# A change to a kernel

A Trainium2 kernel in Tile. Each change is traced through the code before it is run; then its result is given, and at the end why.

## The inputs

From the reference program:

~~~python
D_MODEL = 1024
BATCH = 1
SEQ = 512
DEPTH = 4
CHUNK = 64
QBLOCK = 128
ROPE_THETA = 10000.0
NORM_EPS = 1e-6
N_MIXERS = 3
A_HEADS = 8
A_QK_DIM = 64
A_V_DIM = 2 * A_QK_DIM
A_WIDTH = A_HEADS * A_V_DIM
A_QK_WIDTH = A_HEADS * 2 * A_QK_DIM
A_IN = 2 * A_QK_WIDTH + A_WIDTH + A_WIDTH
B_WIDTH = D_MODEL
B_CONV = 31
B_IN = 3 * B_WIDTH
C_HEADS = 8
C_NOPE = 128
C_ROPE = 64
C_QK = C_NOPE + C_ROPE
C_V = 128
C_Q_LORA = 256
C_KV_LORA = 128
C_WIDTH = C_HEADS * C_V
C_IN = C_Q_LORA + C_KV_LORA + C_ROPE + C_WIDTH
N_A = (DEPTH + 2) // 3
N_B = (DEPTH + 1) // 3
N_C = DEPTH // 3
DEPTH_2 = 2
GRID_W = 64
CTX_LEN = 256
N_EVEN = (DEPTH_2 + 1) // 2
N_ODD = DEPTH_2 // 2
EPS = 1e-6
CHUNK_2 = 128
D_A = D_MODEL
A_GROUPS = 8
A_GROUP_DIM = D_A // A_GROUPS
D_B = D_MODEL
HYENA_ORDER = 2
SHORT_CONV = 3
FILTER_EMB = 33
FILTER_BANDS = (FILTER_EMB - 1) // 2
FILTER_HIDDEN = 64
DECAY_TARGET = 1e-2
FAST_DECAY_PCT = 0.3
SLOW_DECAY_PCT = 1.5
HEAD_DIM = 128
N_HEADS = D_MODEL // HEAD_DIM
def setup_inputs(seed=0):
    out = dict(first_inputs(seed))
    for name, value in second_inputs(seed + 1).items():
        if name != "x":
            out[name + "_2"] = value
    return out
def setup_inputs(seed=0):
    import zlib
    import numpy as np
    out = dict(_drawn_inputs(seed))
    spreads = {}
    factors = {'b_b_in': 3.141,
     'b_conv_b': 2.937,
     'b_ln_b': 4.838,
     'c_norm_g': 4.516,
     'c_cq_norm_g': 7.579,
     'c_ckv_norm_g': 4.888,
     'c_q_norm_g': 6.356,
     'c_k_norm_g': 6.575,
     'gmlp_ln_g_2': 3.204,
     'gmlp_ln_b_2': 3.15,
     'gmlp_b_s_2': 193.39}
    for name, (base, spread) in spreads.items():
        noise = np.random.default_rng([zlib.crc32(name.encode()), seed]).standard_normal(out[name].shape)
        drawn = base * np.exp(spread * noise) if base else spread * noise
        out[name] = __import__('jax').numpy.asarray(drawn.astype(out[name].dtype))
    for name, factor in factors.items():
        out[name] = (out[name] * factor).astype(out[name].dtype)
    return out
~~~

## The kernel

This version passes the check below. Parts that the changes do not touch are left out, as marked.

~~~python
import math
from contextlib import ExitStack
from itertools import chain
import numpy as np
import concourse.bass as bass
import concourse.tile as tile
from concourse import mybir
from concourse.masks import make_identity
F32 = mybir.dt.float32
F32R = mybir.dt.float32r
BF16 = mybir.dt.bfloat16
AF = mybir.ActivationFunctionType
ALU = mybir.AluOpType
AX = mybir.AxisListType
PSUM = bass.MemoryType.PSUM
DRAM = bass.MemoryType.DRAM
P = 128
EPS = 1e-6
def f(ap):
    return ap.bitcast(F32)
class Ctx:
    pass
def setup(es, tc, A, index):
# ... lines 24 to 26 left out
    k.const = es.enter_context(tc.tile_pool(name="const", bufs=1))
    k.dram = es.enter_context(tc.tile_pool(name="dram", bufs=1, space=DRAM))
    k.psp = es.enter_context(tc.tile_pool(name="psp", bufs=1, space=PSUM))
    k.ident = k.const.tile([P, P], F32, name="ident")
# ... lines 31 to 48 left out
        for n, space in self.pools.items():
# ... lines 50 to 59 left out
def ps(k, tag, bufs=1, pool=None):
    return (pool or k.lps).tile([P, 512], F32, tag=tag, name=tag, bufs=bufs)
# ... lines 62 to 67 left out
def st(k, w=8, tag="st"):
    return k.st.tile([P, w], F32, tag=tag, name=tag, bufs=16)
# ... lines 70 to 72 left out
def split(k, H, L, src, act=True):
    nc = k.nc
    if act:
        nc.scalar.activation(out=H, in_=src, func=AF.Copy)
    else:
        nc.vector.tensor_copy(out=H, in_=src)
    nc.vector.tensor_tensor(out=L, in0=src, in1=f(H), op=ALU.subtract)
def wload(k, ap, n, nk, raws=None):
    nc = k.nc
    per = max(1, 1024 // n)
    out = []
    for k0 in range(0, nk, per):
# ... lines 85 to 90 left out
        H = k.wsp.tile([P, kk * n], F32R, tag="wh", name="wh", bufs=k.w_bufs)
        L = k.wsp.tile([P, kk * n], F32R, tag="wl", name="wl", bufs=k.w_bufs)
# ... lines 93 to 100 left out
    for i, ((sh, sl), (mh, ml)) in enumerate(terms):
# ... lines 102 to 104 left out
class Tr:
    def __init__(self, k, nk=8, n=512, pool=None, tag="T", bufs=None, per=4):
        self.pool, self.tag, self.bufs = pool or k.tpool, tag, bufs or k.t_bufs
        self.nk, self.n, self.per = nk, n, per
        self.p = [None] * (-(-nk // per))
    def piece(self, i):
        if self.p[i] is None:
            w = min(self.per, self.nk - self.per * i)
            self.p[i] = tuple(self.pool.tile([P, w, self.n], F32R, tag=self.tag, name=self.tag + c, bufs=self.bufs)
                              for c in "hl")
        return self.p[i]
    def at(self, kk, lo=0, n=None):
        h, l = self.piece(kk // self.per)
        n = self.n - lo if n is None else n
        return h[:, kk % self.per, lo:lo + n], l[:, kk % self.per, lo:lo + n]
def power(k, ss, w, mult, add, tag="st"):
# ... lines 121 to 130 left out
def norm_T(k, xm, g, T, m, b=None):
# ... lines 132 to 134 left out
    sl = slice(m * P, (m + 1) * P)
# ... lines 136 to 141 left out
    for hf in range(2):
# ... lines 143 to 146 left out
        H, L = T.piece(hf)
        t3 = t.rearrange("p (q t) -> p q t", q=4)
# ... lines 149 to 156 left out
        else:
            w3 = s2(k).rearrange("p (q t) -> p q t", q=4)
            for q in range(4):
# ... lines 160 to 163 left out
                else:
                    nc.scalar.activation(out=w3[:, q], in_=t3[:, q], func=AF.Identity, scale=g[:, c:c + 1],
                                         bias=b[:, c:c + 1])
# ... lines 167 to 173 left out
    for _ in add_out_steps(*a, **kw):
        pass
def add_out_steps(k, W, T, nk=8, x=None, nt=4, gate=None, after=None, order=None, off=0, lag=2):
# ... lines 177 to 207 left out
    for _ in turns(*gens):
# ... lines 209 to 225 left out
def prep(i):
# ... lines 227 to 229 left out
    def addvec(name, v, s=0):
        c = col(v)
        index[name] = (s, off[s], c.shape[1])
        vecs[s].append(c)
        off[s] += c.shape[1]
    A["x"] = np.ascontiguousarray(i["x"][0].reshape(4, 128, 1024))
    for j in range(2):
        w = i["a_w_in"][j]
        gs = []
        for u in range(4):
            gs.append([(256 * u, 256 * u + 256), (1024 + 256 * u, 1280 + 256 * u)])
            gs.append([(2048 + 256 * u, 2304 + 256 * u), (3072 + 256 * u, 3328 + 256 * u)])
# ... lines 242 to 248 left out
    A["rope"] = np.ascontiguousarray(np.stack([c, s]).reshape(2, 4, 128, 32).transpose(2, 0, 1, 3))
# ... lines 250 to 273 left out
def second(i, A, addvec):
# ... lines 275 to 278 left out
    for l in range(2):
# ... lines 280 to 286 left out
        for p in range(6):
            A[f"f_dn_{l}_{p}"] = grps(dn[max(0, 512 * p - 256):512 * p + 256], [[(0, 512)], [(512, 1024)]])
# ... lines 289 to 305 left out
    w3 = i["hyena_f_w3"][0].reshape(64, 2, 2, 4, 256).transpose(2, 3, 0, 1, 4).reshape(8, 64, 512)
    A["h_w3"] = np.ascontiguousarray(np.concatenate([w3, w3], 1))
# ... lines 308 to 326 left out
def hyena_consts(n, A):
# ... lines 328 to 342 left out
    for nm, m in (("c", mc), ("s", ms)):
        A[f"h_m{nm}_{n}"] = np.ascontiguousarray(m.reshape(n // 128, 128, n // 2).transpose(1, 0, 2).astype(f32))
# ... lines 345 to 349 left out
    cm = np.cos(th) - sg * np.sin(th)
    fw = np.stack([cp, cm], 1).reshape(n // 2, 2 * n)
    A[f"h_f_{n}"] = np.ascontiguousarray(fw.reshape(n // 256, 128, 2 * n).transpose(1, 0, 2).astype(f32))
    iv = np.stack([cp.T, cm.T], 1).reshape(n, n)
# ... lines 354 to 359 stand in the diff
    nc.sync.dma_start(out=rows, in_=A["a_qk_g"][j:j + 1, :].broadcast_to([P, 128]))
    C = k.lay.tile([P, 4, 2, 64], F32, tag="a_C", name="a_C", bufs=1)
    S = k.lay.tile([P, 4, 2, 64], F32, tag="a_S", name="a_S", bufs=1)
    rope = k.rope
    for t in range(2):
        for hf in range(2):
            cs = slice(32 * hf, 32 * hf + 32)
            ot = slice(32 - 32 * hf, 64 - 32 * hf)
            gown = rows[:, 64 * t + 32 * hf:64 * t + 32 * hf + 32].unsqueeze(1).to_broadcast([P, 4, 32])
            goth = rows[:, 64 * t + 32 - 32 * hf:64 * t + 64 - 32 * hf].unsqueeze(1).to_broadcast([P, 4, 32])
            nc.vector.tensor_tensor(out=C[:, :, t, cs], in0=rope[:, 0, :, :], in1=gown, op=ALU.mult)
            nc.vector.scalar_tensor_tensor(out=S[:, :, t, cs], in0=rope[:, 1, :, :], scalar=(-1.0 if hf == 0 else 1.0),
                                           in1=goth, op0=ALU.mult, op1=ALU.mult)
    return C, S
def a_lambda(k, j, lam_init):
# ... lines 375 to 380 left out
    nc.vector.tensor_reduce(out=s[:, 0:2], in_=pr, axis=AX.X, op=ALU.add)
    nc.scalar.activation(out=s[:, 0:2], in_=s[:, 0:2], func=AF.Exp)
    nc.vector.scalar_tensor_tensor(out=s[:, 2:3], in0=s[:, 1:2], scalar=-lam_init, in1=s[:, 0:1],
                                   op0=ALU.add, op1=ALU.subtract)
    return s[:, 2:3]
def layer_a(k, j, lam_init, T, after, w0=None):
    nc, A = k.nc, k.A
    C, S = a_tables(k, j)
    nlam = a_lambda(k, j, lam_init)
    subg = k.lay.tile([P, 1], F32, tag="a_subg", name="a_subg", bufs=1)
    nc.vector.tensor_scalar(out=subg, in0=vec(k, f"a_sub_{j}"), scalar1=0.5 * (1.0 - lam_init), scalar2=None,
# ... lines 392 to 402 stand in the diff
            t2 = s2(k)
            nc.scalar.activation(out=t2, in_=p, func=AF.Square)
            ss = st(k, 8)
            nc.vector.tensor_reduce(out=ss, in_=t2.rearrange("p (h d) -> p h d", h=8), axis=AX.X, op=ALU.add)
            r = power(k, ss, 8, 1.0 / 64, EPS)
            qn = s2(k)
            nc.vector.tensor_tensor(
                out=qn.rearrange("p (h d) -> p h d", h=8), in0=p.rearrange("p (h d) -> p h d", h=8),
                in1=r.unsqueeze(2).to_broadcast([P, 8, 64]), op=ALU.mult)
            q4 = qn.rearrange("p (t h d) -> p t h d", t=2, h=4)
# ... lines 413 to 416 left out
                                        in1=S[:, m, :, a:a + 32].unsqueeze(2).to_broadcast([P, 2, 4, 32]), op=ALU.mult)
            nc.vector.tensor_tensor(out=q4, in0=q4, in1=C[:, m].unsqueeze(2).to_broadcast([P, 2, 4, 64]), op=ALU.mult)
            nc.vector.tensor_tensor(out=qn, in0=qn, in1=t2, op=ALU.add)
            tr = tps(k)
# ... lines 421 to 427 stand in the diff
            p = tok_mm(k, T, m, w)
            nc.scalar.activation(out=v[:, m, :], in_=p[:, 0:256], func=AF.Copy)
            th = s2(k, 256)
            nc.scalar.activation(out=th, in_=p[:, 256:512], func=AF.Tanh, scale=0.5)
            nc.vector.scalar_tensor_tensor(out=ga[:, m, :], in0=th, scalar=1.0, in1=p[:, 256:512],
                                           op0=ALU.add, op1=ALU.mult)
# ... lines 434 to 440 stand in the diff
            t = ps(k, "tq")
            for b in range(i + 1):
                nc.tensor.transpose(out=t[:, b * P:(b + 1) * P], in_=e[:, 1, b * P:(b + 1) * P], identity=k.ident)
            wT = sa(k)
            nc.scalar.activation(out=wT[:, 0:n], in_=t[:, 0:n], func=AF.Copy)
# ... lines 446 to 450 left out
            ss = st(k, tag="sta", w= 2)
            for h in range(2):
                sq = sa(k, 128, "sa1")
                nc.scalar.activation(out=sq, in_=o[:, h * P:(h + 1) * P], func=AF.Square, accum_out=ss[:, h:h + 1])
            r = power(k, ss, 2, 1.0 / 128, EPS, "sta")
            og = sa(k, 256, "sa2")
            for h in range(2):
                nc.vector.scalar_tensor_tensor(out=og[:, h * P:(h + 1) * P], in0=o[:, h * P:(h + 1) * P],
                                               scalar=r[:, h:h + 1], in1=ga[:, i, h * P:(h + 1) * P],
                                               op0=ALU.mult, op1=ALU.mult)
            late.append(lambda: turn(og))
        def turn(og):
            t = ps(k, "tq")
            for h in range(2):
                nc.tensor.transpose(out=t[:, h * P:(h + 1) * P], in_=og[:, h * P:(h + 1) * P], identity=k.ident)
            H, L = O.piece(u // 2)
            a = 2 * (u % 2)
            Hs, Ls = H[:, a:a + 2, i * P:n], L[:, a:a + 2, i * P:n]
            t3 = t[:, 0:256].rearrange("p (h t) -> p h t", h=2)
            nc.scalar.activation(out=Hs, in_=t3, func=AF.Copy, scale=subg)
# ... lines 471 to 488 stand in the diff
            nc.vector.tensor_tensor(out=c1, in0=rz[:, 1:2], in1=nlam, op=ALU.mult)
            nc.vector.tensor_scalar(out=e[:, 0, 0:n], in0=e[:, 0, 0:n], scalar1=rz[:, 0:1], scalar2=None, op0=ALU.mult)
            nc.vector.scalar_tensor_tensor(out=e[:, 1, 0:n], in0=e[:, 1, 0:n], scalar=c1, in1=e[:, 0, 0:n],
                                           op0=ALU.mult, op1=ALU.add)
            late.flush()
            late.append(lambda h=h, e=e: mix(h, e))
# ... lines 495 to 507 left out
def layer_b(k, T, after, side):
# ... lines 509 to 520 left out
    tok = [k.tpool.tile([P, 2, 1024], F32, tag="T", name="b_tok", bufs=k.t_bufs) for _ in range(2)]
    gate = [k.tpool.tile([P, 4, 512], F32, tag="T", name="b_gate", bufs=k.t_bufs) for _ in range(2)]
    def beside(n):
        for _ in range(n):
            next(side, None)
    def chan(w, off, pb=2):
        p = mmps(k)
        mm3(k, p, [(cut(w[kk], off, P), T.at(kk)) for kk in range(8)])
        return p
    def conv(cs, us):
        acc = [[k.lay.tile([P, 512], F32, tag=t + str(c % 2), name=t, bufs=n) for t, n in (("b_a", 2), ("b_p", 1))]
               for c in cs]
        for t in range(31):
            for c, u, (av, ap) in zip(cs, us, acc):
# ... lines 535 to 541 left out
                else:
                    q = k.lay.tile([P, 512], F32, tag=f"b_m{c % 2}", name="b_m", bufs=4) if t else ap
                    nc.scalar.activation(out=q, in_=uk, func=AF.Copy, scale=w)
# ... lines 545 to 549 left out
    def turn(cs, accs):
        for c, acc in zip(cs, accs):
            t = ps(k, "bt", 2)
            for m in range(4):
                nc.tensor.transpose(out=t[:, m * P:(m + 1) * P], in_=acc[:, m * P:(m + 1) * P], identity=k.ident)
            for m2 in range(2):
                nc.scalar.activation(out=tok[m2][:, :, c * P:(c + 1) * P],
                                     in_=t[:, 256 * m2:256 * m2 + 256].rearrange("p (m q) -> p m q", m=2), func=AF.Copy)
    last = None
    ws = [wload(k, A["b_in"][c], 256, 8) for c in range(2)]
    for cu in range(4):
        us = []
        for c in (2 * cu, 2 * cu + 1):
# ... lines 563 to 565 left out
            nc.scalar.activation(out=th, in_=b, func=AF.Tanh, scale=0.5, bias=hb[:, 8 + c:9 + c])
            a = chan(w, 0)
            ab = s2(k)
            nc.scalar.activation(out=ab, in_=a, func=AF.Identity, bias=bin_[:, c:c + 1])
# ... lines 570 to 572 left out
            us.append(u)
            ws.append(wload(k, A["b_in"][c + 2], 256, 8))
# ... lines 575 to 578 left out
    for g in range(4):
        w = ws.pop(0) if ws else wload(k, A["b_in"][8 + g], 256, 8)
        for c2 in range(2):
# ... lines 582 to 584 left out
            nc.scalar.activation(out=th, in_=p, func=AF.Tanh, scale=0.5, bias=hb[:, 16 + c:17 + c])
            gb = s2(k)
            nc.scalar.activation(out=gb, in_=p, func=AF.Identity, scale=0.25, bias=qb[:, 16 + c:17 + c])
# ... lines 588 to 590 left out
    for m in range(4):
        tm = tok[m // 2][:, m % 2]
        s6 = k.lay.tile([P, 2, 6], F32, tag="b_s6", name="b_s6", bufs=2)
        mv = st(k, 2)
# ... lines 595 to 598 left out
        nc.vector.tensor_scalar(out=tm, in0=tm, scalar1=mv[:, 0:1], scalar2=r, op0=ALU.subtract, op1=ALU.mult)
    for _ in side:
        pass
    O = Tr(k)
    for c in range(8):
        t = ps(k, "bt", 2)
        for m in range(4):
            nc.tensor.transpose(out=t[:, m * P:(m + 1) * P], in_=tok[m // 2][:, m % 2, c * P:(c + 1) * P],
                                identity=k.ident)
        th = s2(k)
        nc.scalar.activation(out=th, in_=t, func=AF.Tanh, scale=hgb[:, 0, c:c + 1], bias=hgb[:, 1, c:c + 1])
        z = s2(k)
        nc.scalar.activation(out=z, in_=t, func=AF.Identity, scale=lg[:, c:c + 1], bias=lb[:, c:c + 1])
        nc.vector.scalar_tensor_tensor(out=z, in0=th, scalar=1.0, in1=z, op0=ALU.add, op1=ALU.mult)
        nc.gpsimd.tensor_tensor(out=z, in0=z, in1=gate[c // 4][:, c % 4], op=ALU.mult)
        H, L = O.at(c)
        split(k, H, L, z)
    add_out(k, A["b_out"], O, after=after)
def layer_c(k, T, after):
    nc, A = k.nc, k.A
    sc = 192.0 ** -0.5
# ... lines 620 to 623 left out
    for t in range(2):
        for hf in range(2):
            a, b = 32 * hf, 32 - 32 * hf
            nc.vector.tensor_tensor(out=C[:, t, :, a:a + 32], in0=k.rope[:, 0],
                                    in1=rows[:, t, a:a + 32].unsqueeze(1).to_broadcast([P, 4, 32]), op=ALU.mult)
            nc.vector.scalar_tensor_tensor(out=S[:, t, :, a:a + 32], in0=k.rope[:, 1],
                                           scalar=(-1.0 if hf == 0 else 1.0),
                                           in1=rows[:, t, b:b + 32].unsqueeze(1).to_broadcast([P, 4, 32]),
                                           op0=ALU.mult, op1=ALU.mult)
    half = k.lay.tile([P, 1], F32, tag="c_half", name="c_half")
    nc.vector.memset(half, 0.5)
    gl = k.lay.tile([P, 3], F32, tag="c_gl", name="c_gl")
# ... lines 636 to 643 stand in the diff
            a, b = 32 * hf, 32 - 32 * hf
            nc.vector.tensor_tensor(out=out[:, :, a:a + 32], in0=x[:, :, b:b + 32],
                                    in1=S[:, t, m, a:a + 32].unsqueeze(1).to_broadcast([P, nh, 32]), op=ALU.mult)
        t1 = k.lay.tile([P, nh, 64], F32, tag="c_t1", name="c_t1", bufs=2)
        nc.vector.tensor_tensor(out=t1, in0=x, in1=C[:, t, m].unsqueeze(1).to_broadcast([P, nh, 64]), op=ALU.mult)
        nc.vector.tensor_tensor(out=out, in0=out, in1=t1, op=ALU.add)
    lp = Late()
    def turn_c(m, cn, kr):
        t = tps(k)
        for q in range(3):
# ... lines 654 to 665 stand in the diff
        lp.flush()
        ss = st(k, 3)
        sq = s2(k)
        for i, (a, n) in enumerate(((0, 256), (256, 128), (384, 64))):
            nc.scalar.activation(out=sq[:, a:a + n], in_=p[:, a:a + n], func=AF.Square, scale=n ** -0.5,
                                 accum_out=ss[:, i:i + 1])
        r = power(k, ss, 3, 1.0, EPS)
        cn = s2(k)
        for i, (a, n) in enumerate(((0, 256), (256, 128), (384, 64))):
# ... lines 675 to 677 left out
        rope(kr[:, 0:1], cn[:, 384:448].unsqueeze(1), 1, m, 1)
        nc.vector.tensor_copy(out=kr[:, 1], in_=kr[:, 0])
        lp.append(lambda m=m, cn=cn, kr=kr: turn_c(m, cn, kr))
    lp.flush()
    O = Tr(k)
    units = {}
    def gates(g):
        w = wload(k, A["c_in1"][g], 256, 8)
        for m in range(4):
            p = tok_mm(k, T, m, w)
            th = s2(k, 256)
            nc.scalar.activation(out=th, in_=p[:, 0:256], func=AF.Tanh, scale=0.5)
            nc.vector.scalar_tensor_tensor(out=ga[m // 2][:, m % 2, 256 * g:256 * g + 256], in0=th, scalar=1.0,
                                           in1=p[:, 0:256], op0=ALU.add, op1=ALU.mult)
# ... lines 692 to 709 stand in the diff
                nc.tensor.transpose(out=t[:, h * P:(h + 1) * P], in_=kn[:, h * P:(h + 1) * P], identity=k.ident)
            nc.scalar.activation(out=kT[:, :, m * P:(m + 1) * P], in_=t[:, 0:256].rearrange("p (h t) -> p h t", h=2), func=AF.Copy,
                                 scale=kg)
        w = wload(k, A["c_uq"][u], 384, 2)
        for m in range(4):
            p = tok_mm(k, cT, m, w)
            lp.flush()
            sq = s2(k)
            nc.scalar.activation(out=sq[:, 0:384], in_=p[:, 0:384], func=AF.Square)
            ss = st(k, 4)
            nc.vector.tensor_reduce(out=ss[:, 0:2], in_=sq[:, 0:256].rearrange("p (h d) -> p h d", h=2), axis=AX.X,
                                    op=ALU.add)
            nc.vector.tensor_reduce(out=ss[:, 2:4], in_=sq[:, 256:384].rearrange("p (h d) -> p h d", h=2), axis=AX.X,
# ... lines 723 to 725 left out
            qn = s2(k)
            for h in range(2):
                nc.vector.tensor_scalar(out=qn[:, h * P:(h + 1) * P], in0=p[:, h * P:(h + 1) * P],
                                        scalar1=r[:, h:h + 1], scalar2=None, op0=ALU.mult)
# ... lines 730 to 737 stand in the diff
            p = tok_mm(k, cT, m, w, off=2)
            lp.flush()
            sl = slice(m * P, (m + 1) * P)
            nc.scalar.activation(out=v[:, m, :], in_=p[:, 256:512], func=AF.Copy)
            ss = st(k, 2)
            sq = s2(k)
            for h in range(2):
                nc.scalar.activation(out=sq[:, h * P:(h + 1) * P], in_=p[:, h * P:(h + 1) * P], func=AF.Square,
                                     accum_out=ss[:, h:h + 1])
# ... lines 747 to 751 left out
            lp.append(lambda m=m, kn=kn: turn_k(m, kn))
            yield
    late = Late()
    def attn(u, i):
        qT, qrT, kT, v = units[u]
        n = (i + 1) * P
        o = ps(k, "o")
        sm = st(k, 2, "sta")
        def mix(h, e):
            t = ps(k, "tq")
            for b in range(i + 1):
                nc.tensor.transpose(out=t[:, b * P:(b + 1) * P], in_=e[:, b * P:(b + 1) * P], identity=k.ident)
            wT = k.lay.tile([P, 512], F32, tag="c_wT", name="c_wT", bufs=2)
            nc.vector.tensor_copy(out=wT[:, 0:n], in_=t[:, 0:n])
            late.append(lambda: sum_up(h, wT))
        def sum_up(h, wT):
# ... lines 768 to 772 left out
            rz = st(k, 2, "sta")
            nc.vector.reciprocal(out=rz, in_=sm)
            og = k.lay.tile([P, 256], F32, tag="c_og", name="c_og", bufs=2)
            for h in range(2):
                c = (2 * u + h) * P
                nc.vector.scalar_tensor_tensor(out=og[:, h * P:(h + 1) * P], in0=o[:, h * P:(h + 1) * P],
                                               scalar=rz[:, h:h + 1], in1=ga[i // 2][:, i % 2, c:c + P],
                                               op0=ALU.mult, op1=ALU.mult)
            late.append(lambda: turn(og))
        def turn(og):
            t = ps(k, "tq")
            for h in range(2):
                nc.tensor.transpose(out=t[:, h * P:(h + 1) * P], in_=og[:, h * P:(h + 1) * P], identity=k.ident)
            H, L = O.piece(u // 2)
            a = 2 * (u % 2)
            Hs, Ls = H[:, a:a + 2, i * P:n], L[:, a:a + 2, i * P:n]
            t3 = t[:, 0:256].rearrange("p (h t) -> p h t", h=2)
            nc.scalar.activation(out=Hs, in_=t3, func=AF.Copy, scale=0.5)
            nc.vector.scalar_tensor_tensor(out=Ls, in0=t3, scalar=half, in1=f(Hs), op0=ALU.mult, op1=ALU.subtract)
# ... lines 792 to 806 stand in the diff
    def ahead(m):
        if m < 3:
            run(attn(3, m + 1))
            late.flush()
# ... lines 811 to 817 left out
    lp.flush()
    run(attn(3, 0))
    add_out(k, A["c_out"], O, after=after, order=ahead)
def mod_setup(k, pool):
# ... lines 822 to 824 left out
    nc.scalar.activation(out=th, in_=c, func=AF.Tanh, scale=0.5)
# ... lines 826 to 832 left out
def mod_layers(k, pool, psum, raw_bufs):
# ... lines 834 to 836 left out
    def columns(l, q, s):
        t = tps(k)
        for b in range(4):
            nc.tensor.transpose(out=t[:, b * P:(b + 1) * P], in_=s[:, b * P:(b + 1) * P], identity=k.ident)
# ... lines 841 to 846 left out
    for l in range(2):
        for q in range(3):
# ... lines 849 to 862 left out
            nc.scalar.activation(out=s, in_=p, func=AF.Copy)
            last = l, q, s
    columns(*last)
def mod_affine(k, pool, l, which, s, tag):
# ... lines 867 to 870 left out
    nc.vector.scalar_tensor_tensor(out=a, in0=k.modT[l][:, o + 8:o + 16, s], scalar=1.0,
                                   in1=vec(k, f"norm{which + 1}_{l}"), op0=ALU.add, op1=ALU.mult)
    return a, sh
def mod_gate(k, pool, l, which, s, tag):
    nc = k.nc
    g = pool.tile([P, 1024], F32, tag=tag, name=tag)
    for h in range(2):
        t = tps(k)
        for b in range(4):
            c = 24 * which + 16 + 4 * h + b
            nc.tensor.transpose(out=t[:, b * P:(b + 1) * P], in_=k.modT[l][:, c:c + 1, s].to_broadcast([P, P]),
                                identity=k.ident)
        nc.scalar.activation(out=g[:, 512 * h:512 * h + 512], in_=t, func=AF.Copy)
    return g
def once(make):
    made = []
    def get():
        if not made:
            made.append(make())
# ... lines 890 to 893 left out
def sine(k, out, arg, t):
    nc = k.nc
    nc.vector.tensor_scalar(out=t, in0=arg, scalar1=1.0 / (2 * math.pi), scalar2=MAGIC, op0=ALU.mult, op1=ALU.add)
    nc.vector.tensor_scalar(out=t, in0=t, scalar1=MAGIC, scalar2=None, op0=ALU.subtract)
# ... lines 898 to 901 left out
def hyena_filters(k, ns, pool, psum, out):
    parts = [hyena_filter(k, n, pool, psum, out, i) for i, n in enumerate(ns)]
    yield from turns(*(p[0] for p in parts))
    yield from parts[0][1]
    for i, p in enumerate(parts):
        yield from turns(p[2], *(q[1] for q in parts[i + 1:i + 2]))
def hyena_filter(k, n, pool, psum, out, j):
    nc, A = k.nc, k.A
    nt = n // P
    nk = n // P
    hk = nk // 2
    dst = k.dram.tile([2, 4, P, nk, 2, 256], F32, name=f"h_spec{n}")
# ... lines 914 to 917 left out
    def room(tag, bufs=1):
# ... lines 919 to 921 left out
    def features():
# ... lines 923 to 928 left out
        sc = pool.tile([P, 4], F32, tag="h_sc", name="h_sc")
        nc.sync.dma_start(out=sc, in_=A["h_sc"])
# ... lines 931 to 935 left out
        nc.vector.tensor_scalar(out=a[0:64], in0=p[0:64, 0:n], scalar1=sc[0:64, 0:1], scalar2=sc[0:64, 1:2],
# ... lines 937 to 948 left out
    def matrices():
        for nm in ("c", "s"):
            H = pool.tile([P, nt, n // 2], F32R, tag=f"h_m{nm}h{n}", name="h_mh")
            L = pool.tile([P, nt, n // 2], F32R, tag=f"h_m{nm}l{n}", name="h_ml")
# ... lines 953 to 960 left out
    def taps(g):
# ... lines 962 to 973 left out
        for t in range(nt):
# ... lines 975 to 990 left out
            else:
                mx = pool.tile([P, 256], F32, tag="h_mx", name="h_mx", bufs=2)
                nc.vector.tensor_tensor(out=mx, in0=ab[:, 0:256], in1=ab[:, 256:512], op=ALU.max)
                nc.gpsimd.tensor_tensor(out=acc, in0=acc, in1=mx, op=ALU.add)
            H, L = (pool.tile([P, 512], F32R, tag=f"h_sd{c}", name="h_hl", bufs=4) for c in "hl")
            nc.scalar.activation(out=H, in_=sd, func=AF.Copy)
            for i, eng in enumerate((nc.vector, nc.gpsimd)):
                sl = slice(256 * i, 256 * i + 256)
# ... lines 999 to 1006 left out
    def transform(g, SD, i, nm):
        MH, ML = mats[nm]
        for kt in range(hk):
            p = bank("h_pt")
            sl = slice(kt * P, (kt + 1) * P)
# ... lines 1012 to 1035 left out
def hyena_tables(k, n, pool, exact):
# ... lines 1037 to 1039 left out
    for nm, nb, w in (("f", h // P, 2 * n), ("i", n // P, 2 * h)):
        src = A[f"h_{nm}_{n}"]
        if exact:
            T = pool.tile([P, nb, w], F32, tag="h_" + nm, name="h_" + nm)
            nc.sync.dma_start(out=T, in_=src)
            out[nm] = (T, None)
        else:
            H = pool.tile([P, nb, w], F32R, tag="h_" + nm + "h", name="h_" + nm + "h")
            L = pool.tile([P, nb, w], F32R, tag="h_" + nm + "l", name="h_" + nm + "l")
# ... lines 1049 to 1055 left out
def conv_input(k, pool, psum, n, spec, o, cg, z, exact):
    nc = k.nc
    h = n // 2
    nb, nk = h // P, n // P
# ... lines 1060 to 1070 left out
    for c in range(2):
# ... lines 1072 to 1080 left out
        t3 = t[:, 0:2 * nb * P].rearrange("p (q c) -> p q c", c=P)
# ... lines 1082 to 1086 left out
def long_conv(k, pool, psum, n, tabs, D, o, cg, z, ready, exact, skip, out, then=None):
    nc = k.nc
    h = n // 2
    nb, nk = h // P, n // P
    F, I = tabs["f"], tabs["i"]
    hg, Z, ZH, ZL = ready
    if exact:
        UV = pool.tile([P, nk, 512], F32, tag="y_uv", name="y_uv")
# ... lines 1095 to 1099 left out
    def forward(kt):
        p = ps(k, "uv", 2, psum)
        for s in range(2):
            ob = p[:, 256 * s:256 * s + 256]
            sl = slice(s * n + kt * P, s * n + kt * P + P)
# ... lines 1105 to 1123 left out
    def back(kt):
        for c in range(2):
            for s in range(2):
                ob = acc[c][:, h * s:h * s + h]
                sl = slice(s * h, (s + 1) * h)
                cs = slice(256 * s + c * P, 256 * s + c * P + P)
                pairs = [(UV[:, kt, cs], I[0][:, kt, sl])] if exact else [
# ... lines 1131 to 1161 left out
def gmlp(k, S, G, psum):
# ... lines 1163 to 1188 left out
    for hh in range(2):
        O = Tr(k, nk=4, n=n, pool=G, tag="g_O", bufs=2)
# ... lines 1191 to 1213 left out
def hyena(k, S, pool, psum, spec, D, exact, after=None):
# ... lines 1215 to 1245 left out
    for cg in range(4):
# ... lines 1247 to 1258 left out
        O = Tr(k, nk=2, n=n, pool=pool, tag="y_O", bufs=2)
# ... lines 1260 to 1266 left out
    for part, nk in enumerate((2, 4, 4, 4, 4, 4)):
# ... lines 1268 to 1296 left out
def layer_attn(k, T, Tc, gate, after, opool):
    nc, A = k.nc, k.A
    sc = 128.0 ** -0.5
    L = k.lay
# ... lines 1301 to 1314 left out
    qT = L.tile([P, 8, 512], F32, tag="t_qT", name="t_qT")
    kT = L.tile([P, 2, 768], F32, tag="t_kT", name="t_kT")
    v = L.tile([P, 6, 256], F32, tag="t_v", name="t_v")
    def normed(p, nh, t, m, rot):
# ... lines 1319 to 1322 left out
        nc.vector.tensor_reduce(out=ss, in_=sq.rearrange("p (h d) -> p h d", h=nh), axis=AX.X, op=ALU.add)
# ... lines 1324 to 1340 left out
    lp = Late()
    def turn_k(m, o):
        t = tps(k)
        for h in range(2):
            nc.tensor.transpose(out=t[:, h * P:(h + 1) * P], in_=o[:, h * P:(h + 1) * P], identity=k.ident)
        nc.scalar.activation(out=kT[:, :, m * P:(m + 1) * P], in_=t[:, 0:256].rearrange("p (h t) -> p h t", h=2),
                             func=AF.Copy)
    w = wload(k, A["t_qkv"][2], 512, 8)
    for m in (2, 3, 4, 5, 0, 1):
        p = tok_mm(k, Tc if m < 2 else T, m if m < 2 else m - 2, w)
        lp.flush()
        nc.scalar.activation(out=v[:, m, :], in_=p[:, 256:512], func=AF.Copy)
        o = normed(p, 2, 1, m - 2, m >= 2)
        lp.append(lambda m=m, o=o: turn_k(m, o))
    lp.flush()
    tables(0, nc.gpsimd)
    gate = gate()
    def proj(g):
        def turn_q(m, o):
            t = tps(k)
            for h in range(4):
                nc.tensor.transpose(out=t[:, h * P:(h + 1) * P], in_=o[:, h * P:(h + 1) * P], identity=k.ident)
            nc.scalar.activation(out=qT[:, 4 * g:4 * g + 4, m * P:(m + 1) * P],
                                 in_=t.rearrange("p (h t) -> p h t", h=4), func=AF.Copy)
        w = wload(k, A["t_qkv"][g], 512, 8)
        for m in range(4):
            p = tok_mm(k, T, m, w)
            lp.flush()
            o = normed(p, 4, 0, m, True)
            lp.append(lambda m=m, o=o: turn_q(m, o))
        lp.flush()
    O = Tr(k, pool=opool(), tag="t_O", bufs=4)
    scores = k.lps.tile([P, 1536], F32, name="sc")
    late = Late()
    def attn(g, i):
        o = ps(k, "o")
        sm = st(k, 4, "sta")
        def mix(h, e):
            wT = L.tile([P, 768], F32, tag="t_wT", name="t_wT", bufs=2)
            for a, n in ((0, 4), (4, 2)):
                t = tps(k) if a else ps(k, "tq")
                for b in range(n):
                    nc.tensor.transpose(out=t[:, b * P:(b + 1) * P], in_=e[:, (a + b) * P:(a + b + 1) * P],
                                        identity=k.ident)
                if a:
                    nc.vector.tensor_copy(out=wT[:, a * P:(a + n) * P], in_=t[:, 0:n * P])
                else:
                    nc.scalar.activation(out=wT[:, 0:n * P], in_=t[:, 0:n * P], func=AF.Copy)
            late.append(lambda: sum_up(h, wT))
        def sum_up(h, wT):
# ... lines 1391 to 1395 left out
            rz = st(k, 4, "sta")
            nc.vector.reciprocal(out=rz, in_=sm)
            og = L.tile([P, 512], F32, tag="t_og", name="t_og", bufs=2)
# ... lines 1399 to 1401 left out
            late.append(lambda: turn(og))
        def turn(og):
            t = ps(k, "tq")
            for h in range(4):
                nc.tensor.transpose(out=t[:, h * P:(h + 1) * P], in_=og[:, h * P:(h + 1) * P], identity=k.ident)
            H, Lo = O.piece(g)
            sl = slice(i * P, (i + 1) * P)
            split(k, H[:, :, sl], Lo[:, :, sl], t.rearrange("p (h t) -> p h t", h=4))
        for h in range(4):
            s, pieces = ((scores[:, 0:768], ((0, 512), (512, 256))),
                         (scores[:, 768:1536], ((0, 256), (256, 512))))[h % 2]
            ql = qT[:, 4 * g + h, i * P:(i + 1) * P]
            for a, n in pieces:
                nc.tensor.matmul(out=s[:, a:a + n], lhsT=ql, rhs=kT[:, g, a:a + n], start=True, stop=True)
            mx = st(k, 1, "sta")
            nc.vector.reduce_max(out=mx, in_=s, axis=AX.X)
            nm = st(k, 1, "sta")
            nc.vector.tensor_scalar(out=nm, in0=mx, scalar1=-sc, scalar2=None, op0=ALU.mult)
            e = L.tile([P, 768], F32, tag="t_e", name="t_e", bufs=2)
            nc.scalar.activation(out=e, in_=s, func=AF.Exp, scale=sc, bias=nm, accum_out=sm[:, h:h + 1])
            late.flush()
            late.append(lambda h=h, e=e: mix(h, e))
# ... lines 1424 to 1442 left out
def first_block(k):
    k.raw_bufs, k.w_bufs, k.t_bufs, k.s2_bufs, k.s4_bufs = 2, 5, 8, 4, 2
    norms = ["a_norm_0", "b_norm_g", "c_norm_g", "a_norm_1"]
    with Scope(k, raw=None, wsp=None, tpool=None, tmp=None, st=None):
        k.nc.sync.dma_start(out=k.x[:, 0], in_=k.A["x"][0])
        k.nc.scalar.activation(out=st(k, 1), in_=k.neghalf[:, 0:1], func=AF.Square)
        k.vecs[0] = vecs(k, k.st, 0)
        raws = []
        for i in range(4):
            if i % 2 == 0:
                t = k.tpool.tile([P, 2, 1024], F32, tag="T", name="w_first", bufs=k.t_bufs)
            raws.append(t[:, i % 2])
            k.nc.sync.dma_start(out=raws[i], in_=k.A["a_in_0"][0][:, 1024 * i:1024 * i + 1024])
        for m in range(1, 4):
# ... lines 1457 to 1467 stand in the diff
            if m == 0:
                w0 = wload(k, None, 512, 8, raws)
        for i in range(4):
            T2, after = None, None
            if i < 3:
                T2 = Tr(k)
                def after(m, T2=T2, g=norms[i + 1]):
                    norm_T(k, k.x[:, m], vec(k, g), T2, m)
            with Scope(k, lay=None, lps=PSUM):
                if i == 1:
                    k.nbank = lambda: ps(k, "bt", 2)
                else:
                    k.nbank = lambda: ps(k, "sc", 3)
# ... lines 1481 to 1487 left out
            T = T2
def second_block(k, out):
# ... lines 1490 to 1501 left out
    with Scope(k, raw=None, wsp=None, tmp=None, st=None):
        with Scope(k, side="right", cx=None):
# ... lines 1504 to 1506 left out
            Tc = Tr(k, n=256, pool=k.cx, tag="Tc", bufs=4)
# ... lines 1508 to 1516 left out
            T = Tr(k)
# ... lines 1518 to 1525 left out
        T2 = Tr(k)
        k.hg_bufs, k.y_bufs, k.yf_bufs, k.pq_bufs = 3, 2, 2, 2
        with Scope(k, hyl=None, hyps=PSUM):
            k.nbank = lambda: ps(k, "uv", 2, k.hyps)
            k.xn = lambda m: k.hyl.tile([P, 1024], F32, tag="y_z" + "hl"[m % 2], name="xn")
            run(hyena(k, Sl, k.hyl, k.hyps, *specs[512], False, after=lambda m: norm(k.x[:, m], (0, 1, 0), T2, m)))
        affine(1)
        T = T2
        c1 = Scope(k, side="right", cx=None)
        c1.__enter__()
        T1 = Tr(k, n=256, pool=k.cx, tag="Tc", bufs=4)
        with Scope(k, lay=None, lps=PSUM):
            k.nbank = lambda: ps(k, "fc", 2)
# ... lines 1539 to 1544 left out
            T2, T3 = Tr(k), Tr(k, n=256, pool=k.cx, tag="Tc", bufs=4)
            ffn(k, 0, [(T, 512, k.x, lambda: mod_gate(k, k.lay, 0, 1, 0, "gate0"), lambda m: norm(k.x[:, m], (1, 0, 0), T2, m)),
                       (T1, 256, ctx, lambda: mod_gate(k, k.lay, 0, 1, 1, "gate1"), lambda m: norm(ctx[:, m], (1, 0, 1), T3, m))])
        T = T2
        T2 = Tr(k)
        with Scope(k, lay=None, lps=PSUM):
            turn = [0]
            def nbank():
                turn[0] += 1
                return ps(k, "tq") if turn[0] % 2 else tps(k)
# ... lines 1555 to 1562 left out
        T = T2
        with Scope(k, lay=None, lps=PSUM):
# ... lines 1565 to 1573 left out
def kernel(**inputs):
# ... lines 1575 to 1579 left out
    for name, a in arrays.items():
        a = np.ascontiguousarray(a)
        feed[f"in_{name}_dram"] = a
        aps[name] = nc.dram_tensor(f"in_{name}_dram", a.shape, mybir.dt.from_np(a.dtype), kind="ExternalInput").ap()
# ... lines 1584 to 1588 left out
~~~

## The check

Each version is built for the chip and then run in the instruction-level simulator with its race detector on. The run must end, and the outputs must be finite and agree with the reference within bounds. A version can fail by a data race, a semaphore race, a deadlock, NaN or inf, wrong values, a read of memory that it has not written, or a refusal by the build. The simulator fills memory that was never written with NaN and refuses most reads of bytes that still belong to an earlier tile. Tile gives a tile its slot at its first write; tiles of one tag take their slots in the order in which the code first writes them, while other ready work may be reordered; a deadlock over slots is found when the kernel is built.

## Change 1, to the kernel above

~~~diff
--- before.py
+++ after.py
@@ -354,6 +354,16 @@
     A[f"h_i_{n}"] = np.ascontiguousarray(iv.reshape(n // 128, 128, n).transpose(1, 0, 2).astype(f32))
 def sa(k, w=512, tag="sa"):
     return k.lay.tile([P, w], F32, tag=tag, name=tag, bufs=2)
+def chunk_mask(k):
+    mask = k.lay.tile([P, 512], F32, name="mask", bufs=1)
+    k.nc.gpsimd.memset(mask, 0.0)
+    k.nc.gpsimd.memset(mask[0:64, 448:512], -1e30)
+    return mask
+def softmax_exp(k, mask, e, s, scale, mn, sm):
+    n = s.shape[-1]
+    k.nc.vector.tensor_tensor_reduce(out=e, in0=s, in1=mask[:, 512 - n:512], scale=-scale, scalar=3e38, op0=ALU.add,
+                                     op1=ALU.min, accum_out=mn)
+    k.nc.scalar.activation(out=e, in_=e, func=AF.Exp, scale=-1.0, bias=mn, accum_out=sm)
 def a_tables(k, j):
     nc, A = k.nc, k.A
     rows = s2(k)[:, 0:128]
@@ -392,11 +402,12 @@
                             op0=ALU.mult)
     O = Tr(k)
     units = {}
+    mask = chunk_mask(k)
     def proj(u):
-        qk = k.lay.tile([P, 4, 512], F32, tag="a_qk", name="a_qk", bufs=2)
+        qk = tuple(k.lay.tile([P, 4, 512], F32R, tag="a_qk" + c, name="a_qk" + c, bufs=1) for c in "hl")
         v = k.lay.tile([P, 4, 256], F32, tag="a_v", name="a_v", bufs=2)
         ga = k.lay.tile([P, 4, 256], F32, tag="a_g", name="a_g", bufs=2)
-        units[u] = (qk[:, 0:2], qk[:, 2:4], v, ga)
+        units[u] = (qk, v, ga)
         w = w0 if w0 and u == 0 else wload(k, A[f"a_in_{j}"][2 * u], 512, 8)
         for m in range(4):
             p = tok_mm(k, T, m, w)
@@ -421,7 +432,7 @@
             for q in range(4):
                 nc.tensor.transpose(out=tr[:, q * P:(q + 1) * P], in_=qn[:, q * P:(q + 1) * P], identity=k.ident)
             sl = slice(m * P, (m + 1) * P)
-            nc.scalar.activation(out=qk[:, :, sl], in_=tr.rearrange("p (h t) -> p h t", h=4), func=AF.Copy)
+            split(k, qk[0][:, :, sl], qk[1][:, :, sl], tr.rearrange("p (h t) -> p h t", h=4))
             yield
         w = wload(k, A[f"a_in_{j}"][2 * u + 1], 512, 8)
         for m in range(4):
@@ -434,7 +445,7 @@
             yield
     late = Late()
     def attn(u, i):
-        qT, kT, v, ga = units[u]
+        qk, v, ga = units[u]
         n = (i + 1) * P
         o = ps(k, "o")
         def mix(h, e):
@@ -471,18 +482,16 @@
             nc.vector.scalar_tensor_tensor(out=Ls, in0=t3, scalar=subg, in1=f(Hs), op0=ALU.mult, op1=ALU.subtract)
         for h in range(2):
             e = k.lay.tile([P, 2, 512], F32, tag="e", name="e", bufs=3)
-            mx = st(k, tag="sta", w= 2)
+            mn = st(k, tag="sta", w= 2)
             sm = st(k, tag="sta", w= 2)
+            sc = [ps(k, "sc", 3) for _ in range(2)]
+            for j, (a, b) in enumerate(((0, 0), (0, 1), (1, 0))):
+                for m in range(2):
+                    r = slice(64 * m, 64 * m + 64)
+                    nc.tensor.matmul(out=sc[m][:, 0:n], lhsT=qk[a][r, h, i * P:n], rhs=qk[b][r, 2 + h, 0:n],
+                                     start=(j == 0), stop=(j == 2))
             for m in range(2):
-                s = ps(k, "sc", 3)
-                nc.tensor.matmul(out=s[:, 0:n], lhsT=qT[64 * m:64 * m + 64, h, i * P:n],
-                                 rhs=kT[64 * m:64 * m + 64, h, 0:n], start=True, stop=False)
-                nc.tensor.matmul(out=s[:, n - 64:n], lhsT=k.mrow, rhs=k.mneg, start=False, stop=True)
-                nc.vector.reduce_max(out=mx[:, m:m + 1], in_=s[:, 0:n], axis=AX.X)
-                nm = st(k, tag="sta", w= 1)
-                nc.vector.tensor_scalar(out=nm, in0=mx[:, m:m + 1], scalar1=-0.125, scalar2=None, op0=ALU.mult)
-                nc.scalar.activation(out=e[:, m, 0:n], in_=s[:, 0:n], func=AF.Exp, scale=0.125, bias=nm,
-                                     accum_out=sm[:, m:m + 1])
+                softmax_exp(k, mask, e[:, m, 0:n], sc[m][:, 0:n], 0.125, mn[:, m:m + 1], sm[:, m:m + 1])
             rz = st(k, tag="sta", w= 2)
             nc.vector.reciprocal(out=rz, in_=sm)
             c1 = st(k, tag="sta", w= 1)
@@ -636,8 +645,9 @@
     nc.vector.tensor_copy(out=gl[:, 0:2], in_=vec(k, "c_cq_g"))
     nc.vector.tensor_copy(out=gl[:, 2:3], in_=vec(k, "c_ckv_g"))
     qg, kg = vec(k, "c_qn_g"), vec(k, "c_kn_g")
-    cT = Tr(k, nk=3)
-    krT = k.lay.tile([P, 512], F32, tag="c_krT", name="c_krT")
+    cT = Tr(k, nk=4)
+    krT = cT.at(3)
+    mask = chunk_mask(k)
     ga = [k.tpool.tile([P, 2, 1024], F32, tag="T", name="c_ga", bufs=k.t_bufs) for _ in range(2)]
     def rope(out, x, t, m, nh):
         for hf in range(2):
@@ -654,12 +664,12 @@
             nc.tensor.transpose(out=t[:, q * P:(q + 1) * P], in_=cn[:, q * P:(q + 1) * P], identity=k.ident)
         nc.tensor.transpose(out=t[:, 384:512], in_=kr.rearrange("p a b -> p (a b)"), identity=k.ident)
         sl = slice(m * P, (m + 1) * P)
-        nc.scalar.activation(out=krT[:, sl], in_=t[:, 384:512], func=AF.Copy)
         w3 = s2(k)[:, 0:384].rearrange("p (q t) -> p q t", q=3)
         nc.vector.tensor_tensor(out=w3, in0=t[:, 0:384].rearrange("p (q t) -> p q t", q=3),
                                 in1=gl.unsqueeze(2).to_broadcast([P, 3, P]), op=ALU.mult)
         H, L = cT.piece(0)
-        split(k, H[:, :, sl], L[:, :, sl], w3)
+        split(k, H[:, 0:3, sl], L[:, 0:3, sl], w3)
+        split(k, H[:, 3, sl], L[:, 3, sl], t[:, 384:512])
     w = wload(k, A["c_in0"][0], 448, 8)
     for m in range(4):
         p = tok_mm(k, T, m, w)
@@ -692,18 +702,21 @@
             yield
     def proj(u):
         qT = k.lay.tile([P, 2, 512], F32, tag="c_qT", name="c_qT", bufs=2)
-        qrT = k.lay.tile([P, 512], F32, tag="c_qrT", name="c_qrT", bufs=2)
+        qrT = k.lay.tile([P, 2, 512], F32R, tag="c_qrT", name="c_qrT", bufs=2)
         kT = k.lay.tile([P, 2, 512], F32, tag="c_kT", name="c_kT", bufs=2)
         v = k.lay.tile([P, 4, 256], F32, tag="c_v", name="c_v", bufs=2)
         units[u] = (qT, qrT, kT, v)
-        def turn_q(m, qn):
+        def turn_q(m, qn, qr):
             t = tps(k)
-            for q in range(3):
+            for q in range(2):
                 nc.tensor.transpose(out=t[:, q * P:(q + 1) * P], in_=qn[:, q * P:(q + 1) * P], identity=k.ident)
+            for h in range(2):
+                nc.tensor.transpose(out=t[:, (2 + h) * P:(3 + h) * P], in_=f(qr[:, h].rearrange("p a b -> p (a b)")),
+                                    identity=k.ident)
             sl = slice(m * P, (m + 1) * P)
             nc.scalar.activation(out=qT[:, :, sl], in_=t[:, 0:256].rearrange("p (h t) -> p h t", h=2), func=AF.Copy,
                                  scale=qg)
-            nc.scalar.activation(out=qrT[:, sl], in_=t[:, 256:384], func=AF.Copy)
+            nc.scalar.activation(out=qrT[:, :, sl], in_=t[:, 256:512].rearrange("p (h t) -> p h t", h=2), func=AF.Copy)
         def turn_k(m, kn):
             t = tps(k)
             for h in range(2):
@@ -730,8 +743,11 @@
             xr = k.lay.tile([P, 2, 64], F32, tag="c_xr", name="c_xr", bufs=2)
             nc.vector.tensor_tensor(out=xr, in0=p[:, 256:384].rearrange("p (h d) -> p h d", h=2),
                                     in1=r[:, 2:4].unsqueeze(2).to_broadcast([P, 2, 64]), op=ALU.mult)
-            rope(qn[:, 256:384].rearrange("p (h d) -> p h d", h=2), xr, 0, m, 2)
-            lp.append(lambda m=m, qn=qn: turn_q(m, qn))
+            xo = qn[:, 256:384].rearrange("p (h d) -> p h d", h=2)
+            rope(xo, xr, 0, m, 2)
+            qr = k.lay.tile([P, 2, 2, 64], F32R, tag="c_qr", name="c_qr", bufs=2)
+            split(k, qr[:, :, 0], qr[:, :, 1], xo)
+            lp.append(lambda m=m, qn=qn, qr=qr: turn_q(m, qn, qr))
             yield
         w = wload(k, A["c_ukv"][u], 512, 1)
         for m in range(4):
@@ -792,15 +808,11 @@
         for h in range(2):
             s = ps(k, "sc", 3)
             nc.tensor.matmul(out=s[:, 0:n], lhsT=qT[:, h, i * P:n], rhs=kT[:, h, 0:n], start=True, stop=False)
-            nc.tensor.matmul(out=s[:, 0:n], lhsT=qrT[64 * h:64 * h + 64, i * P:n], rhs=krT[64 * h:64 * h + 64, 0:n],
-                             start=False, stop=False)
-            nc.tensor.matmul(out=s[:, n - 64:n], lhsT=k.mrow, rhs=k.mneg, start=False, stop=True)
-            mx = st(k, 1, "sta")
-            nc.vector.reduce_max(out=mx, in_=s[:, 0:n], axis=AX.X)
-            nm = st(k, 1, "sta")
-            nc.vector.tensor_scalar(out=nm, in0=mx, scalar1=-sc, scalar2=None, op0=ALU.mult)
+            for b in range(2):
+                nc.tensor.matmul(out=s[:, 0:n], lhsT=qrT[:, h, i * P:n], rhs=krT[b][:, 0:n], start=False, stop=(b == 1))
+            mn = st(k, 1, "sta")
             e = k.lay.tile([P, 512], F32, tag="c_e", name="c_e", bufs=3)
-            nc.scalar.activation(out=e[:, 0:n], in_=s[:, 0:n], func=AF.Exp, scale=sc, bias=nm, accum_out=sm[:, h:h + 1])
+            softmax_exp(k, mask, e[:, 0:n], s[:, 0:n], sc, mn, sm[:, h:h + 1])
             late.flush()
             late.append(lambda h=h, e=e: mix(h, e))
             yield
@@ -1457,11 +1469,6 @@
             k.nc.sync.dma_start(out=k.x[:, m], in_=k.A["x"][m])
         k.rope = k.st.tile([P, 2, 4, 32], F32, name="rope", bufs=1)
         k.nc.scalar.dma_start(out=k.rope, in_=k.A["rope"])
-        k.mrow = k.st.tile([1, P], BF16, name="mrow", bufs=1)
-        k.nc.vector.memset(k.mrow, 0.0)
-        k.nc.vector.memset(k.mrow[:, 0:64], 1.0)
-        k.mneg = k.st.tile([1, 64], BF16, name="mneg", bufs=1)
-        k.nc.vector.memset(k.mneg, -1e30)
         T = Tr(k)
         for m in range(4):
             norm_T(k, k.x[:, m], vec(k, norms[0]), T, m)
~~~

### Trace

1. The hunks in order.
- `chunk_mask`: a [P,512] F32 tile in `k.lay`, two gpsimd memsets. `softmax_exp`: one fused VectorE op, then Exp in place.
- `layer_a`: mask made; `a_qk` (8 KiB, bufs=2) becomes `a_qkh` and `a_qkl` (F32R, 8 KiB, bufs=1 each).
- `layer_a` transposes now end in `split`; `attn` unpacks `qk, v, ga`.
- `layer_a` scores: two `sc` banks open at once, three F32R products each; mask matmul and max chain removed.
- `layer_c`: `cT` has nk=4, `krT = cT.at(3)`, mask made; `turn_c` splits the fourth block too.
- `layer_c` proj: `qrT` is [P,2,512] F32R, new `c_qr`, `turn_q` does four transposes.
- `layer_c` scores: qT·kT in F32, then two F32R products.
- `first_block`: `mrow` and `mneg` removed.

2. Mask values. The second memset overwrites part of what the first wrote in the same tile, so Tile orders them, and every byte is written. For i=0, n=128, the slice is `mask[:, 384:512]`, whose last 64 columns are -1e30 on partitions 0-63. For i=3, n=512, the slice is whole. The removed matmul put -1e30 on `s[:, n-64:n]` for the rows where `mrow` was 1, which are 0-63. The masks agree.

3. Is the softmax algebra right? The fused op gives e = -scale·(s+mask), with the minimum started at 3e38. So mn = -scale·max. Exp then computes exp(-e + mn) = exp(scale·s - scale·max). A masked element gives e near 1.25e29 in `layer_a` and 7.2e28 in `layer_c`; exp of its negative is 0. Every row keeps unmasked columns: row 0 at i=0 has columns 0-63. The sum is at least 1, and no inf arises.

4. Operand legality there: `s` is in PSUM and mask in SBUF, so one tensor input is from PSUM, which the Trainium skill's PSUM page allows. Output `e` and `mn` are in SBUF. Both start at partition 0. The Exp reads `mn` across engines; Tile adds the wait. `e` is read and written elementwise at the same addresses.

5. `layer_a` banks. `sc = [ps(...), ps(...)]` are separate tiles from a tag with three slots. m=0 uses partitions 0-63 and always `sc[0]`; m=1 uses 64-127 and always `sc[1]`. Row tiles of one bank may not write together, by the PSUM page; here each row tile has its own bank. j=0 starts each bank, j=1 adds, j=2 stops. A start clears bits of its own bank only. Terms: hh, hl, lh, the usual split product; only ll is dropped. Index h of 0-1 for q and 2+h for k matches the old `qk[:, 0:2]` and `qk[:, 2:4]`.

6. Names: the loop variable `j` is local to `attn`; `proj` still uses the layer's `j`. `r` as a slice does not reach `mix`, which has its own. `sc` in `layer_a` is a list inside `attn`, and 0.125 is passed as a literal. In `layer_c`, `sc` is still the float.

7. Does bufs=1 deadlock in `layer_a`? Units are likely interleaved (driver lines left out). The first write of `a_qkh` for unit u+1 waits for all reads of unit u. Blocked proj work holds `tps`, `s2` and `st` slots. `attn` uses `sc`, `o`, `tq`, `sa*`, `e`, `sta` and O's own slots of tag `T`, and reads v and ga of its own unit, bufs=2. None is held by the blocked work, and ready work may pass it. Unit u's scores finish and release the slots, after which proj continues. The cost is time only, as far as printed lines show.

8. `layer_c` layouts. `qr[:, h]` flattened is 64 high then 64 low values, so `qrT[:, h]` has high on partitions 0-63 and low on 64-127. `kr[:,1]` copies `kr[:,0]`, so krT holds the key twice, in H and in L. Product b=0 gives (qh+ql)·kH and b=1 gives (qh+ql)·kL; the sum is the full product. Four transposes fill columns 0-511 of one bank. Copying `t` into F32R keeps already split values. Both F32R operands come from F32R writes. `H[:,3,sl]` is written for m=0..3 before proj reads; krT is all written.

9. Does `cT` now live too long? It was freed after the last proj; now scores read it to attn(3,3). Tag `T` has 8 slots: T 4, cT 2, ga 2; O takes T's 4 after the gates. T2 in `after` wants 4: previously cT's 2 and ga's 2, now all wait for attn(3,3). `norm_T` takes `sc` banks through `nbank`, two per token block, perhaps held until T2 has slots.

10. Test of that. `run(attn(3, 0))` precedes `add_out`, and `ahead(m)` runs attn(3,m+1), evidently before block m: attn(3,3) comes at ahead(2). If only after(0) precedes it, two of three `sc` slots are held and the third serves the scores one head at a time. If after(1) also came earlier, the third would be held and the build would find a cycle. `lag=2` points to `after` trailing its block, but lines 177-207 are left out, so this stays an unproven risk.

11. Space. `layer_a`: qk 16 KiB before and after, mask +2 KiB. `layer_c`: qrT +4, c_qr +2, mask +2, krT -2, so +6 KiB. Printed `layer_c` tiles come to about 50 KiB against about 55 KiB for old `layer_a` in the same scope, so of these two the larger is `layer_a` at +2 KiB. Printed shared pools (T 64, weights 40, x 16, s2 8, with raw and s4 inferred near 16) plus 57 give about 201 KiB plus small vectors, below 208. The total cannot be closed exactly.

12. Removed `mrow`/`mneg`: both score loops dropped their uses; no printed line still reads them. `sta` has fewer tiles per head.

13. Forecast: values, banks and ordering close. The riskiest new access is the score read of krT inside the `T` pool; space is the second. A pass is expected, with a slot deadlock as the main alternative.

Verdict before the run: it passes the check (chance of passing: 70 in 100).

### Result

The version passed the check. It also gave the right result on a Trainium2 chip.

## Why change 1 passed

A near version was refused by the build:

~~~text
ValueError: Not enough space for pool "lay" with 71.0625 kb per partition, max_allocated=0 in MemoryType.SB. There was 55.875 kb per partition left
  Pool allocated at kernel.py:53
  line 1593, in kernel: program(tc, aps, out, index)
  line 1447, in program: with ExitStack() as es:
~~~

From that version to this one (the hunks that bear on the fault; 5 others are left out):

~~~diff
--- before.py
+++ after.py
@@ -355,7 +355,12 @@
 def sa(k, w=512, tag="sa"):
     return k.lay.tile([P, w], F32, tag=tag, name=tag, bufs=2)
-def softmax_exp(k, e, s, scale, mn, sm):
+def chunk_mask(k):
+    mask = k.lay.tile([P, 512], F32, name="mask", bufs=1)
+    k.nc.gpsimd.memset(mask, 0.0)
+    k.nc.gpsimd.memset(mask[0:64, 448:512], -1e30)
+    return mask
+def softmax_exp(k, mask, e, s, scale, mn, sm):
     n = s.shape[-1]
-    k.nc.vector.tensor_tensor_reduce(out=e, in0=s, in1=k.mask[:, 512 - n:512], scale=-scale, scalar=3e38, op0=ALU.add,
+    k.nc.vector.tensor_tensor_reduce(out=e, in0=s, in1=mask[:, 512 - n:512], scale=-scale, scalar=3e38, op0=ALU.add,
                                      op1=ALU.min, accum_out=mn)
     k.nc.scalar.activation(out=e, in_=e, func=AF.Exp, scale=-1.0, bias=mn, accum_out=sm)
@@ -398,6 +403,7 @@
     O = Tr(k)
     units = {}
+    mask = chunk_mask(k)
     def proj(u):
-        qk = tuple(k.lay.tile([P, 4, 512], F32R, tag="a_qk" + c, name="a_qk" + c, bufs=2) for c in "hl")
+        qk = tuple(k.lay.tile([P, 4, 512], F32R, tag="a_qk" + c, name="a_qk" + c, bufs=1) for c in "hl")
         v = k.lay.tile([P, 4, 256], F32, tag="a_v", name="a_v", bufs=2)
         ga = k.lay.tile([P, 4, 256], F32, tag="a_g", name="a_g", bufs=2)
@@ -640,6 +646,7 @@
     nc.vector.tensor_copy(out=gl[:, 2:3], in_=vec(k, "c_ckv_g"))
     qg, kg = vec(k, "c_qn_g"), vec(k, "c_kn_g")
-    cT = Tr(k, nk=3)
-    krT = tuple(k.lay.tile([P, 512], F32R, tag="c_krT" + c, name="c_krT" + c) for c in "hl")
+    cT = Tr(k, nk=4)
+    krT = cT.at(3)
+    mask = chunk_mask(k)
     ga = [k.tpool.tile([P, 2, 1024], F32, tag="T", name="c_ga", bufs=k.t_bufs) for _ in range(2)]
     def rope(out, x, t, m, nh):
@@ -695,12 +702,9 @@
             yield
     def proj(u):
-        qT, kT = (tuple(k.lay.tile([P, 2, 512], F32R, tag=t + c, name=t + c, bufs=2) for c in "hl") for t in ("c_qT", "c_kT"))
+        qT = k.lay.tile([P, 2, 512], F32, tag="c_qT", name="c_qT", bufs=2)
         qrT = k.lay.tile([P, 2, 512], F32R, tag="c_qrT", name="c_qrT", bufs=2)
+        kT = k.lay.tile([P, 2, 512], F32, tag="c_kT", name="c_kT", bufs=2)
         v = k.lay.tile([P, 4, 256], F32, tag="c_v", name="c_v", bufs=2)
         units[u] = (qT, qrT, kT, v)
-        def scaled(H, L, t, g):
-            t3 = t.rearrange("p (h t) -> p h t", h=2)
-            nc.scalar.activation(out=H, in_=t3, func=AF.Copy, scale=g)
-            nc.vector.scalar_tensor_tensor(out=L, in0=t3, scalar=g, in1=f(H), op0=ALU.mult, op1=ALU.subtract)
         def turn_q(m, qn, qr):
             t = tps(k)
@@ -1467,7 +1470,4 @@
         k.rope = k.st.tile([P, 2, 4, 32], F32, name="rope", bufs=1)
         k.nc.scalar.dma_start(out=k.rope, in_=k.A["rope"])
-        k.mask = k.st.tile([P, 512], F32, name="mask", bufs=1)
-        k.nc.vector.memset(k.mask, 0.0)
-        k.nc.vector.memset(k.mask[0:64, 448:512], -1e30)
         T = Tr(k)
         for m in range(4):
~~~

The tightest place is the room for `lay`. In `layer_a` the near version's printed tiles sum in KiB to C and S 4, `a_qkh` and `a_qkl` with `bufs=2` 32, `a_v` 8, `a_g` 8, `e` 12, `sa` 4, `sa1` 1, `sa2` 2. That makes 71, and small tiles explain the last 0.0625 of the message's 71.0625; 55.875 were left.

The line `tag="a_qk" + c, name="a_qk" + c, bufs=1` takes 16 off. The mask moves from `k.st` to `k.lay`, which adds 2 to the pool and should free 2 outside it. So `layer_a` needs 57.0625 of about 57.875, a margin near 0.8 KiB.

`layer_c` would also have been too large: its printed near tiles sum to about 68. Plain F32 `qT` and `kT` save 16. `krT = cT.at(3)` saves 4, because the fourth block widens a piece in a slot that tag T already sizes at 8 KiB. The mask adds 2, leaving about 50.

The deciding rule, that a pool must fit in what is left, comes from the message. Single-buffered `a_qk` brings no slot cycle, as the pass shows: its last readers are unit u's score matmuls, whose printed operands come from unit u alone.

The trace in hindsight. Step 11 decided it: its 57 for `layer_a` recounts correctly. Its total of "about 201 KiB" used inferred pools and left the small vectors uncounted, so it could not show how little room was left; the message implies about 0.8 KiB spare.

Step 9 is false in "now all wait for attn(3,3)": `ga[i // 2]` gives `ga[0]` its last reads in attn(3,1), and `ga[1]` waited for attn(3,3) before the change too. Only `cT` is held longer.

Steps 7, 9 and 10 rested on left-out driver and `add_out` lines. The pass settles their deadlock doubts. Step 13 ranked the slot risk above space, while the near version's run shows space as the tight limit. The claim that the third `sc` slot closes the risk stays a guess, not run separately.

To carry over. When a change splits a double-buffered tile into a high and a low tile, sum that layer's pool in bytes with every tag's `bufs`, and count a moved constant in both pools.
